# A change to a kernel

A Trainium2 kernel in raw Bass. Each change is traced through the code before it is run; then its result is given, and at the end why.

## The inputs

From the reference program:

~~~python
D_MODEL = 1024
BATCH = 1
SEQ = 256
DEPTH = 2
D_FF = 2816
NORM_EPS = 1e-6
LRU_WIDTH = 512
LRU_HEADS = 8
LRU_HEAD_DIM = LRU_WIDTH // LRU_HEADS
LRU_CONV_WIDTH = 4
LRU_C = 8.0
MLA_HEADS = 8
QK_NOPE_DIM = 64
QK_ROPE_DIM = 32
V_HEAD_DIM = 64
Q_LORA_RANK = 384
KV_LORA_RANK = 256
ROPE_THETA = 10000.0
Q_BLOCK = 128
CONV_CH = 512
CONV_WIDTH = 31
N_BRANCH = 3
IN_A = 2 * LRU_WIDTH
IN_B = Q_LORA_RANK + KV_LORA_RANK + QK_ROPE_DIM
IN_C = 2 * CONV_CH
IN_G = N_BRANCH * D_MODEL
D_IN = IN_A + IN_B + IN_C + IN_G
MAX_POS_OFFSET = 4096
HEAD_DIM = 64
FOX_HEADS = 4
NSA_HEADS = 8
NSA_KV_GROUPS = 2
DIL_HEADS = 4
MIX_WIDTH = (FOX_HEADS + NSA_HEADS + DIL_HEADS) * HEAD_DIM
DIL_PATTERNS = ((128, 1), (512, 4), (2048, 16))
ROPE_THETA_2 = 500000.0
ROPE_DIM = HEAD_DIM // 4
CMP_BLOCK = 32
CMP_STRIDE = 16
CMP_HIDDEN = 4 * HEAD_DIM
SEL_BLOCK = 64
SEL_TOPK = 16
NSA_WINDOW = 512
CONV_WIDTH_2 = 3
RMS_EPS = 1e-6
NEG_INF = -1e30
FORCE_SCORE = 1e9
N_IN = sum(IN_SPLITS)
def setup_inputs(seed=0):
    out = dict(first_inputs(seed))
    for name, value in second_inputs(seed + 1).items():
        if name != "x":
            out[name + "_2"] = value
    return out
def setup_inputs(seed=0):
    import zlib
    import numpy as np
    out = dict(_drawn_inputs(seed))
    spreads = {}
    factors = {'ffn1_norm': 3.328,
     'lru_b_gate': 32.303,
     'q_norm': 8.0,
     'kv_norm': 5.043,
     'conv_ln_g': 2.842,
     'ffn2_norm': 3.959,
     'b_nsa_gate_2': 8.0,
     'cmp_pos_k_2': 4.987,
     'conv_b_2': 4.937,
     'conv_ln_b': 5.925,
     'conv_b_out': 3.657}
    for name, (base, spread) in spreads.items():
        noise = np.random.default_rng([zlib.crc32(name.encode()), seed]).standard_normal(out[name].shape)
        drawn = base * np.exp(spread * noise) if base else spread * noise
        out[name] = __import__('jax').numpy.asarray(drawn.astype(out[name].dtype))
    for name, factor in factors.items():
        out[name] = (out[name] * factor).astype(out[name].dtype)
    return out
~~~

## The kernel

This version passes the check below. Parts that the changes do not touch are left out, as marked.

~~~python
import concourse.bass as bass
from concourse import mybir
from contextlib import ExitStack
import numpy as np
F32 = mybir.dt.float32
F32R = mybir.dt.float32r
I32 = mybir.dt.int32
ACT = mybir.ActivationFunctionType
ALU = mybir.AluOpType
AX = mybir.AxisListType
T = 256
P = 128
D = 1024
KT = D // P
DEPTH = 2
FF = 2816
FT = FF // P
HALF = FT // 2
BLOCK = P * P
RAW_SLOTS = 2
SPLIT_SLOTS = 4
AHEAD = 3
# ... lines 23 to 26 left out
RAW_UNITS1 = 2
# ... lines 28 to 31 left out
FFN_UNITS = [16] * FT + [HALF] * (2 * KT)
UNIT_ORDER1 = ([("pa", i) for i in range(4)]
               + [("pb", 0), ("pb", 1), ("lr", 0), ("pb", 2)]
               + [("pc", i) for i in range(4)]
               + [("uq", 0), ("uq", 2), ("uk", 0)]
               + [(kind, t) for kind in "ABC" for t in range(KT)]
               + [("O", i) for i in range(5)])
# ... lines 39 to 44 stand in the diff
QKV_HEADS, NOPE, ROPE, VD = 8, 64, 32, 64
MLA_SCALE = (NOPE + ROPE) ** -0.5
CONV_TAPS, LRU_TAPS = 31, 4
def columns(fields):
    at, out = 0, {}
# ... lines 50 to 59 left out
def first_steps():
# ... lines 61 to 73 left out
    for u in range(8):
        s.append(("B", u))
        if u == MU_AFTER:
# ... lines 77 to 89 stand in the diff
    def __init__(self, steps, freer=FREER, fixed=FIXED_BANK):
        self.mark, self.bank, self.freer = {}, {}, {}
        marks = 0
        self.freed_until, main, last, self.before = {"a": 0, "v": 0}, 0, {}, {}
        for kind, i in steps:
# ... lines 95 to 126 left out
        self.marks, self.last = marks, last
class Signal:
    def __init__(self, sem, per, ahead=0):
        self.sem, self.per, self.ahead = sem, per, ahead
# ... lines 131 to 138 left out
    last = {("lr", 0): ("li", 1), ("uq", 0): ("uq", 1), ("uq", 2): ("uq", 3), ("uk", 0): ("uv", 1)}
# ... lines 140 to 154 left out
KC, VC, NQ, KS, KW, FQ, FK, DQ, DK, FGATE = 0, 1, 2, 6, 7, 8, 10, 12, 14, 16
# ... lines 156 to 165 left out
MIX2_BESIDE = {0: [("R", 0), ("f", 8)], 1: [("win", 0), ("va", 0)], 2: [("win", 1), ("va", 1)], 3: [("win", 2), ("f", 4)], 4: [("win", 3)],
               5: [("win", 4), ("f", 5)], 7: [("ca", 0), ("cmp", 0)], 8: [("ca", 1), ("cmp", 1)], 9: [("ct", 0)],
# ... lines 168 to 174 stand in the diff
    values = lambda n: ("W" if n in LAST_OF_TILE else "V", n)
# ... lines 176 to 188 left out
WIN = 2 * 512 + 96
# ... lines 190 to 192 left out
UNITS2 = [8 if u == ("f", 8) else UNIT_BLOCKS2[u[0]] for u in UNIT_ORDER2] + FFN_UNITS
# ... lines 194 to 205 left out
CONST2, NCONST2 = columns([("perm", P), ("dil", 384), ("pick", FOX_HEADS * P), ("cmp_bias", 2 * SLOT), ("cmp_keep", 2 * SLOT),
# ... lines 207 to 212 stand in the diff
    with ExitStack() as ctx:
        def sbuf(name, shape, dt=F32, stack=ctx):
            return stack.enter_context(nc.sbuf_tensor(name, shape, dt))
        raw = sbuf("raw", [P, RAW_SLOTS, 16 * P])
        w_hi = sbuf("w_hi", [P, SPLIT_SLOTS, 16 * P], F32R)
        w_lo = sbuf("w_lo", [P, SPLIT_SLOTS, 16 * P], F32R)
        x = sbuf("x", [P, KT, T])
        h_hi = sbuf("h_hi", [P, KT, T], F32R)
        h_lo = sbuf("h_lo", [P, KT, T], F32R)
        const = sbuf("const", [P, NCONST])
        vec = sbuf("vec", [P, NVEC])
        scr = sbuf("scr", [P, KT, T])
        sq = sbuf("sq", [P, 2, T])
        acc = sbuf("acc", [P, T])
        std = sbuf("std", [P, T])
        rinv = sbuf("rinv", [P, T + 2])
# ... lines 229 to 242 left out
        with ExitStack() as phase:
# ... lines 244 to 250 left out
            conv = sbuf("conv", [P, 4, T], F32, phase)
            derived = sbuf("derived", [P, 64], F32, phase)
            probs1 = sbuf("probs1", [P, 2, 384], F32, phase)
            probs_t1 = sbuf("probs_t1", [P, 2, 384], F32, phase)
# ... lines 255 to 277 stand in the diff
        key_pe = q1[:, 5]
# ... lines 279 to 300 left out
        with ExitStack() as phase:
            feat = sbuf("feat", [P, 17, T], F32, phase)
            win = sbuf("win", [P, WIN], F32, phase)
# ... lines 304 to 309 left out
        banks = [ctx.enter_context(nc.psum_tensor(f"bank{b}", [P, 512], F32)) for b in range(8)]
        def col(name, n=0, at=VEC1, rows=slice(0, P)):
            return vec[rows, at[name] + n:at[name] + n + 1]
        def signal(name, per=0, ahead=0):
            return Signal(ctx.enter_context(nc.semaphore(name)), per, ahead)
# ... lines 315 to 320 left out
        class Work:
# ... lines 322 to 326 left out
            def out(self, group):
                return banks[self.g.bank[group]] if group in self.g.bank else None
            def done(self, layer, group, more=0):
                return self.done_sem(layer, self.g.mark[group] + more)
            def bank_free(self, layer, group):
                before = self.g.before[group]
                wrapped = before is None
                before = before or self.g.last[self.g.bank[group]]
                who, n = self.g.freer[before]
                s = self.freed[who]
                return s(layer, n - s.per) if wrapped else s(layer, n)
# ... lines 338 to 349 left out
            def freed_sem(self, group):
                return self.freed[self.g.freer[group][0]].sem
            def taken(self, layer, group, more=0):
                who, n = self.g.freer[group]
                return self.freed[who](layer, n + more)
        work1 = Work("1", layer_steps1())
# ... lines 356 to 373 left out
        n1 = Norms("1", 3, 3)
# ... lines 375 to 382 left out
        rate_ready = signal("rate_ready", 1)
# ... lines 384 to 412 stand in the diff
        m_hi_ready = signal("m_hi_ready", KT)
        m_split = signal("m_split", KT)
        max_ready = signal("max_ready", QKV_HEADS)
# ... lines 416 to 422 stand in the diff
        n2 = Norms("2", 4, 2)
# ... lines 424 to 454 left out
        hid2_made = signal("hid2_made", FT)
# ... lines 456 to 461 stand in the diff
                sp.wait_ge(stream.lo_ready.sem, more + (s - RAW_SLOTS + 1))
            sp.dma_start(raw[:, s % RAW_SLOTS, 0:n], src).then_inc(stream.raw_full[s % RAW_SLOTS].sem, 16)
        def split_hi(act, s, more=0, half=0):
            n, before = stream.units[s] * P, s - SPLIT_SLOTS
            act.wait_ge(stream.raw_full[s % RAW_SLOTS].sem, half * 16 + 16 * (s // RAW_SLOTS + 1))
# ... lines 467 to 473 stand in the diff
                act.wait_ge(stream.raw_full[s % RAW_SLOTS].sem, 16 * (s // RAW_SLOTS + 1))
                act.wait_ge(*work.done_sem(l, mark))
            at = slice(half * half_n, (half + 1) * half_n)
            act.activation(w_hi[:, s % SPLIT_SLOTS, at], raw[:, s % RAW_SLOTS, at],
                           ACT.Copy).then_inc(stream.hi_ready.sem if half else half_hi_ready.sem, 1)
        def split_lo_part(dve, l, s, half):
            half_n = stream.units[s] * P // 2
            at = slice(half * half_n, (half + 1) * half_n)
            if half:
                dve.wait_ge(stream.hi_ready.sem, s + 1)
            else:
                dve.wait_ge(*half_hi_ready(l, 2))
            last = dve.tensor_tensor(w_lo[:, s % SPLIT_SLOTS, at], raw[:, s % RAW_SLOTS, at],
                                     w_hi[:, s % SPLIT_SLOTS, at].bitcast(F32), ALU.subtract)
# ... lines 488 to 495 stand in the diff
            pe.wait_ge(stream.lo_ready.sem, more + (s + 1))
        class Splitter:
            def __init__(self, one, units):
                self.one, self.next, self.units = one, 0, units
            def until(self, s):
                while self.next <= min(s, self.units - 1):
                    self.one(self.next)
                    self.next += 1
        def product(pe, out, s, block, x_hi, x_lo, start, stop, skip=False):
            hi = w_hi[:, s % SPLIT_SLOTS, block * P:block * P + P]
            lo = w_lo[:, s % SPLIT_SLOTS, block * P:block * P + P]
            pe.matmul(out, hi, x_hi, start=start, stop=False, skip_group_check=skip)
            pe.matmul(out, hi, x_lo, start=False, stop=False, skip_group_check=skip)
            return pe.matmul(out, lo, x_hi, start=False, stop=stop, skip_group_check=skip)
# ... lines 510 to 528 left out
        def by_tiles(pe, work, l, groups, tile_ready, tile_used=None, stat_after=None, stat=None):
            outs = [(work.out(g)[:, half * T:half * T + T], s, half) for g, s in groups for half in range(2)]
            for k in range(KT):
# ... lines 532 to 540 left out
                if tile_used is not None and k < KT - 1:
# ... lines 542 to 547 stand in the diff
            pe.matmul(out, x_hi, hi, start=start, stop=False)
            pe.matmul(out, x_lo, hi, start=False, stop=False)
            return pe.matmul(out, x_hi, lo, start=False, stop=stop)
        def norm_pe(pe, work, nm, l, n, tokens=False):
            pe.wait_ge(*nm.sq_summed(l, KT * n + KT))
            pe.wait_ge(*work.bank_free(l, ("stat", n)))
# ... lines 554 to 570 left out
        def norm_act_root(act, work, nm, l, n, into, width=T, loaded=False):
# ... lines 572 to 577 left out
        def gain1(l, n, t):
            return const[:, bass.ds(t + (CONST["gain1"] + KT * (3 * l + n)), 1)]
# ... lines 580 to 591 left out
        def true_high(act, nm, l, gain, work, last_raw, beside=None):
            for t in range(KT):
                if t == KT // 2 and beside is not None:
                    beside()
                act.wait_ge(*nm.x_scaled(l, t + 1))
                act.wait_ge(*(nm.raw_used(l, t + 1) if t < KT - 1 else work.done(l, last_raw)))
                act.activation(h_hi[:, t], scr[:, t], ACT.Identity, scale=gain(t)).then_inc(nm.true_hi_ready.sem, 1)
# ... lines 599 to 618 left out
        def ffn_pe(pe, work, nm, l, w, at, n, m, hidden, raw_units):
# ... lines 620 to 629 left out
            def opening_unit(j):
                s = at + j
                pe.wait_ge(stream.hi_ready.sem, s + 1)
                for half in range(2):
                    for k in range(KT):
                        if j == 0 and half == 0:
                            pe.wait_ge(*nm.h_ready(l, KT * m + k + 1))
                        out, block = banks[j][:, half * T:half * T + T], slice((half * KT + k) * P, (half * KT + k + 1) * P)
# ... lines 638 to 784 left out
        def load_loop(sp, src, at, count, skip=0):
# ... lines 786 to 813 left out
        def softmax_act_exp(act, probs, row, parity, ready, signal_):
# ... lines 815 to 817 left out
            act.activation(probs[:, parity, P:384], probs[:, parity, P:384], ACT.Exp,
                           bias=row[:, 8 * parity + 1:8 * parity + 2],
# ... lines 820 to 830 left out
        def softmax_act_norm(act, probs, row, parity, ready, signal_):
            act.wait_ge(*ready)
            act.activation(probs[:, parity, 0:P], probs[:, parity, 0:P], ACT.Identity,
                           scale=row[:, 8 * parity + 4:8 * parity + 5])
            act.activation(probs[:, parity, P:384], probs[:, parity, P:384], ACT.Identity,
                           scale=row[:, 8 * parity + 5:8 * parity + 6]).then_inc(signal_.sem, 1)
        UNIT_OF = {u: n for n, u in enumerate(UNIT_ORDER1)}
        for u, same in ((("lr", 1), ("lr", 0)), (("li", 0), ("lr", 0)), (("li", 1), ("lr", 0)), (("uq", 1), ("uq", 0)),
                        (("uq", 3), ("uq", 2)), (("uk", 1), ("uk", 0)), (("uv", 0), ("uk", 0)), (("uv", 1), ("uk", 0))):
            UNIT_OF[u] = UNIT_OF[same]
# ... lines 841 to 846 stand in the diff
            weights_ready(pe, at1 + 1)
            by_tiles(pe, work, l, [(("pa", i), at1 + i) for i in range(2)], lambda k: n1.h_ready(l, KT + k + 1), n1.raw_used,
                     3, lambda: norm_pe(pe, work, n1, l, 1))
            weights_ready(pe, at1 + 2)
            by_tiles(pe, work, l, [(("pa", 2), at1 + 2)], lambda k: n1.true_ready(l, k + 1))
            for kind, i in STEPS1[3:]:
# ... lines 853 to 855 left out
                if kind in ("stat_lat", "stat_mu", "stat_ln"):
                    if kind == "stat_lat":
                        pe.wait_ge(*work.taken(l, ("pb", 2)))
# ... lines 859 to 872 left out
                if kind == "S":
                    pe.wait_ge(*q_ready(l, i // 2 + 1))
                    if i == 0:
                        pe.wait_ge(*key_rope_ready(l, 1))
                        pe.wait_ge(*work.taken(l, ("uk", 1)))
# ... lines 878 to 882 left out
                if kind == "V":
                    pe.wait_ge(*work.taken(l, ("T", 2 * i + 1)))
                    pe.wait_ge(*work.bank_free(l, g))
                    if i == 0:
                        pe.wait_ge(*work.taken(l, ("uv", 1)))
                    for e in range(2):
                        h = 2 * i + e
                        last = values_pe(pe, out[64 * e:64 * e + 64, 0:T],
# ... lines 891 to 933 stand in the diff
                    for half, k in order:
# ... lines 935 to 939 left out
        def lam_root_act(act, l):
            act.wait_ge(*lam_ready(l, 1))
            act.activation(derived[:, 28:32], derived[:, 24:28], ACT.Exp, scale=-1.0).then_inc(lam_exp.sem, 1)
        def mixer1_act(act, l, split):
            work, at1 = work1, LAYER1_AT[l] + MIX1_AT
            for kind, i in EVAC1:
# ... lines 946 to 958 stand in the diff
                        t, src = 2 * i + half, out[:, half * T:half * T + T]
                        if t < 5:
                            act.activation(scr[:, t], src, ACT.Square, bias=col("b_pb", t))
# ... lines 962 to 964 left out
                    last.then_inc(work.freed_sem(g), 1)
                    if i == 1:
                        act.preload_act_table_set(SIGMOID)
                    if i == 2:
                        act.wait_ge(*ratio_ready(l, 1))
                        act.activation(r_g[:], r_g[:], ACT.Exp, scale=0.5).then_inc(root_ready.sem, 1)
                elif kind == "stat_lat":
                    split.until(at1 + UNIT_OF["pc", 0] + AHEAD)
                    act.wait_ge(*work.done(l, g))
                    act.activation(lat_acc[:, 0:T], out[:, 0:T], ACT.Ln, scale=1.0 / 384, bias=eps_col)
# ... lines 975 to 984 stand in the diff
                        act.wait_ge(*work.taken(l, ("pc", i - 2)))
                    act.activation(gate[:, i % 2], out[:, T:2 * T], ACT.Sigmoid, bias=col("b_pc", 4 + i)).then_inc(sig_ready.sem, 1)
                elif kind == "pa":
                    if i < RAW_UNITS1:
                        act.wait_ge(*work.taken(l, g))
                        act.activation(pad_r[:, i, LRU_TAPS - 1:], pad_r[:, i, LRU_TAPS - 1:], ACT.Identity, bias=col("b_pa", i))
                        act.activation(gelu[:, i], gelu[:, i], ACT.Gelu_apprx_tanh, bias=col("b_pa", 4 + i)).then_inc(pa_ready.sem, 1)
                    else:
                        act.wait_ge(*work.done(l, g))
                        act.activation(pad_r[:, i, LRU_TAPS - 1:], out[:, 0:T], ACT.Identity, bias=col("b_pa", i))
                        act.activation(gelu[:, i], out[:, T:2 * T], ACT.Gelu_apprx_tanh,
                                       bias=col("b_pa", 4 + i)).then_inc(work.freed_sem(g), 1)
                elif kind == "uq":
                    if i == 0:
                        act.wait_ge(*key_turned(l, 1))
                        act.activation(k1[64:96], key_pe[64:96].unsqueeze(1).to_broadcast([32, QKV_HEADS, T]),
                                       ACT.Copy).then_inc(key_rope_ready.sem, 1)
# ... lines 1002 to 1013 left out
                elif kind in ("lr", "li"):
                    act.wait_ge(*work.done(l, g))
                    into, bias = (r_g, "lru_br") if kind == "lr" else (i_g, "lru_bi")
# ... lines 1017 to 1019 left out
                    last.then_inc(work.freed_sem(g), 1)
                    if g == ("li", 1):
# ... lines 1022 to 1029 left out
                        act.drain()
                        act.activation(ratio, r_g[:], ACT.Ln, scale=-2.0, bias=tiny_col)
# ... lines 1032 to 1037 stand in the diff
                    act.wait_ge(*work.done(l, g))
# ... lines 1039 to 1047 stand in the diff
                    if n >= 2:
                        act.wait_ge(*merge_step(l, n - 1))
                    last = act.activation(gate[:, i % 2], out[:, 0:T], ACT.Tanh, scale=0.5,
                                          bias=derived[:, BRANCH_VEC[kind] + i:BRANCH_VEC[kind] + i + 1])
                    if kind == "C":
                        act.activation(y_b[:, i % 2], out[:, T:2 * T], ACT.Identity,
# ... lines 1054 to 1062 stand in the diff
                    act.activation(std[:], out[:, 0:T], ACT.Ln, scale=1.0 / 512, bias=eps_col)
                    act.drain().then_inc(work.freed_sem(g), 1)
                    act.activation(std[:], std[:], ACT.Exp, scale=-0.5).then_inc(ln_std.sem, 1)
# ... lines 1066 to 1074 stand in the diff
                elif kind == "O":
                    if i == 2:
# ... lines 1077 to 1106 left out
            yield
# ... lines 1108 to 1114 stand in the diff
                for pair, j in ((pair, j) for pair in range(2) for j in range(CONV_TAPS)):
# ... lines 1116 to 1128 left out
            def low_merged(i):
                dve.wait_ge(*m_hi_ready(l, i + 1))
                dve.tensor_tensor(m_lo[:, i], merged[:, i], m_hi[:, i].bitcast(F32), ALU.subtract).then_inc(m_split.sem, 1)
            def convolve(n):
                for _ in range(n):
                    next(tap, None)
# ... lines 1135 to 1141 stand in the diff
                        lam = vec[:, VEC1["lam"]:VEC1["lam"] + 4]
                        dve.tensor_scalar(derived[:, 36:40], lam, -1.0, None, ALU.mult)
# ... lines 1144 to 1150 stand in the diff
                        dve.drain()
                        dve.tensor_tensor(derived[:, 40:44], derived[:, 40:44], derived[:, 36:40], ALU.add)
# ... lines 1153 to 1161 stand in the diff
                    for j in range(LRU_TAPS):
                        w = col("lru_w", LRU_TAPS * i + j)
                        if j == 0:
                            dve.tensor_scalar(xa[:, i], pad_r[:, i, 0:T], w, col("lru_b", i), ALU.mult, ALU.add)
                        else:
                            dve.drain()
# ... lines 1168 to 1176 stand in the diff
                    dve.tensor_tensor(i_g[:], i_g[:], xa[:], ALU.mult)
                elif kind == "pb" and i == 2:
                    dve.drain()
                    dve.wait_ge(*root_ready(l, 1))
                    dve.tensor_tensor(i_g[:], i_g[:], r_g[:], ALU.mult)
                    dve.drain()
                    for t in range(4):
                        dve.tensor_tensor_scan(xa[:, t], a_t[:, t], i_g[:, t], 0.0, ALU.mult, ALU.add)
                    dve.drain()
                    dve.tensor_tensor(xa[:], xa[:], gelu[:], ALU.mult).then_inc(ya_made.sem, 1)
                elif kind == "stat_lat":
                    split.until(at1 + UNIT_OF["pc", 0] + AHEAD)
                    dve.wait_ge(*lat_std(l, 1))
                    for t in range(5):
                        gain = col("q_norm", t) if t < 3 else col("kv_norm", t - 3)
# ... lines 1192 to 1201 stand in the diff
                                             ALU.add, ALU.mult).then_inc(work.freed_sem(g), 1)
# ... lines 1203 to 1210 left out
                elif kind == "uq":
# ... lines 1212 to 1218 left out
                    dve.tensor_tensor(b, view[96:128], trig1[96:128].unsqueeze(1).to_broadcast([32, 2, T]),
                                      ALU.mult).then_inc(work.freed_sem(g), 1)
# ... lines 1221 to 1223 left out
                elif kind in ("uk", "uv"):
                    convolve(TAPS_AT[kind])
                elif kind == "S":
# ... lines 1227 to 1237 stand in the diff
                        dve.wait_ge(*gate_ready(l, i + 1))
# ... lines 1239 to 1245 stand in the diff
                            low_merged(i - 1)
                        dve.wait_ge(*work.taken(l, g))
                        dve.scalar_tensor_tensor(sq[:, i % 2], gate[:, i % 2], 1.0, y_b[:, i % 2], ALU.add, ALU.mult)
                    else:
                        dve.wait_ge(*gate_ready(l, KT + i + 1))
                        dve.scalar_tensor_tensor(sq[:, i % 2], gate[:, i % 2], 1.0, out[:, T:2 * T], ALU.add,
                                                 ALU.mult).then_inc(work.freed_sem(g), 1)
                    dve.drain()
                    dve.tensor_tensor(merged[:, i], merged[:, i], sq[:, i % 2], ALU.add).then_inc(merge_step.sem, 1)
# ... lines 1255 to 1265 stand in the diff
                    dve.drain()
                    dve.tensor_tensor(conv[:], conv[:], std[:].unsqueeze(1).to_broadcast([P, 4, T]),
                                      ALU.subtract).then_inc(centred.sem, 1)
# ... lines 1269 to 1272 left out
                elif kind == "O":
                    dve.wait_ge(*work.done(l, g))
# ... lines 1275 to 1277 left out
                    dve.drain().then_inc(work.freed_sem(g), 1)
# ... lines 1279 to 1286 left out
        def head2(n):
# ... lines 1288 to 1295 left out
            q, k, at, bias = (FQ, FK, 0, fox_bias[:, head]) if kind == "fox" else (DQ, DK, 256, c2("dil", width=384))
# ... lines 1297 to 1644 left out
            dve.drain().then_inc(work2.freed_sem(("O", i)), 1)
# ... lines 1646 to 1781 left out
        def packed(w, units, at, l, count=1):
# ... lines 1783 to 1785 left out
        block = ctx.enter_context(nc.Block())
# ... lines 1787 to 1837 left out
        def _(act):
# ... lines 1839 to 1847 left out
            for l in range(DEPTH):
                at = LAYER1_AT[l]
                split.until(at + FFN_AHEAD - 1)
                norm_act_root(act, work1, n1, l, 0, rinv)
# ... lines 1852 to 1858 stand in the diff
                split.until(at + FFN1_AT + FFN_AHEAD - 1)
                norm_act_root(act, work1, n1, l, 2, rinv)
# ... lines 1861 to 1956 left out
        for half in range(2):
# ... lines 1958 to 1965 left out
    pa, pb, pc, pg = np.split(w, [1024, 1696, 2720], axis=1)
    key = np.concatenate([np.zeros((D, 64), w.dtype), pe_swapped(pb[:, 640:672])], axis=1)
    lat = np.concatenate([pb[:, 0:640], key], axis=1)
    uq = i["w_uq"][l].reshape(384, QKV_HEADS, NOPE + ROPE)
    uq = np.concatenate([uq[..., :NOPE], pe_swapped(uq[..., NOPE:])], axis=-1)
    ukv = i["w_ukv"][l].reshape(256, QKV_HEADS, NOPE + VD)
    uk = np.ascontiguousarray(ukv[..., :NOPE]).reshape(256, -1)
    uv = np.ascontiguousarray(ukv[..., NOPE:]).reshape(256, -1)
# ... lines 1974 to 1982 left out
    for kind, n in UNIT_ORDER1:
# ... lines 1984 to 1995 left out
        elif kind in branches:
# ... lines 1997 to 2027 left out
    freq, phase = np.zeros((P, 1)), np.zeros((P, 1))
# ... lines 2029 to 2057 left out
    for kind, n in UNIT_ORDER2:
        if kind == "f":
            out.append(tiles_of(tiles, F_TILES[n]))
        elif kind in ("va", "vb"):
            out.append(unit(tile_blocks((va if kind == "va" else vb)[512 * n:512 * n + 512])))
        elif kind in ("ca", "cmp"):
# ... lines 2064 to 2125 left out
~~~

## The check

Each version is built for the chip and then run in the instruction-level simulator with its race detector on. The run must end, and the outputs must be finite and agree with the reference within bounds. A version can fail by a data race, a semaphore race, a deadlock, NaN or inf, wrong values, a read of memory that it has not written, or a refusal by the build. The simulator fills memory that was never written with NaN and refuses most reads of bytes that still belong to an earlier tile.

## Change 1, to the kernel above

~~~diff
--- before.py
+++ after.py
@@ -39,6 +39,7 @@
 UNIT_BLOCKS1 = dict(pa=16, pb=16, lr=8, pc=16, uq=12, uk=16, A=12, B=12, C=12, O=16)
 MIX1_UNITS = [8 if u in (("O", 3), ("O", 4)) else UNIT_BLOCKS1[u[0]] for u in UNIT_ORDER1]
 UNITS1 = FFN_UNITS + MIX1_UNITS + FFN_UNITS
+PARTED1 = [dict(lr=0, uq=0, uk=0, A=8, B=8, C=8).get(u[0], n) for u, n in zip(UNIT_ORDER1, MIX1_UNITS)]
 MIX1_AT = len(FFN_UNITS)
 FFN1_AT = MIX1_AT + len(MIX1_UNITS)
 assert len(UNITS1) % SPLIT_SLOTS == 0
@@ -77,13 +78,18 @@
             s.append(("stat_mu", 0))
         if u == LN_AFTER:
             s.append(("stat_ln", 0))
-    return s + [("C", t) for t in range(8)] + [("O", i) for i in range(5)]
-MU_AFTER, LN_AFTER = 4, 6
+    for t in range(8 + GATES_AHEAD):
+        if t < 8:
+            s.append(("Cg", t))
+        if t >= GATES_AHEAD:
+            s.append(("C", t - GATES_AHEAD))
+    return s + [("O", i) for i in range(5)]
+MU_AFTER, LN_AFTER, GATES_AHEAD = 6, 7, 2
 STEPS1 = first_steps()
-EVAC1 = list(STEPS1)
+EVAC1 = [g for g in STEPS1 if g[0] != "Cg"]
 EVAC1.remove(("stat_lat", 0))
 EVAC1.insert(EVAC1.index(("pc", 0)), ("stat_lat", 0))
-FREER = dict(pb="a", pc="v", pa="a", stat_lat="a", uq="v", uk="a", uv="a", lr="a", li="a", S="v", T="a", V="v",
+FREER = dict(pb="a", pc="v", pa="a", stat_lat="a", uq="v", uk="a", uv="a", lr="a", li="a", S="v", T="a", V="a",
              A="v", C="a", B="v", O="v", stat_mu="v", stat_ln="a", stat="a", up="v", down="v") | {("pa", 0): "v", ("pa", 1): "v"}
 FIXED_BANK = dict(stat_lat=7, stat_mu=7, stat_ln=7, stat=7, T=6, V=7)
 class Groups:
@@ -168,7 +174,7 @@
                10: [("f", 6), ("c2", 0)], 11: [("cum", 0)], 12: [("SC", 0), ("f", 7)], 13: [("cum", 1), ("R", 6)],
                14: [("R", 7), ("TC", 0)], 16: [("J", 0)], 17: [("K", 0)], 18: [("K", 1)], 20: [("J", 1)], 21: [("K", 2)], 23: [("K", 3)],
                25: [("K", 4)], 27: [("K", 5)]}
-NOT_ON_PE = ("win",)
+NOT_ON_PE = ("win", "Cg")
 PROBS2 = 4
 def second_steps():
     s = list(MIX2_FIRST)
@@ -207,6 +213,7 @@
                            ("own", NSA_HEADS)])
 NVEC = max(NVEC1, NVEC2)
 ALL_UNITS = UNITS1 * DEPTH + UNITS2 * DEPTH
+PARTED = (FFN_UNITS + PARTED1 + FFN_UNITS) * DEPTH + UNITS2 * DEPTH
 LAYER1_AT = [l * len(UNITS1) for l in range(DEPTH)]
 LAYER2_AT = [DEPTH * len(UNITS1) + l * len(UNITS2) for l in range(DEPTH)]
 def build(nc, io):
@@ -255,23 +262,17 @@
             row1 = sbuf("row1", [P, 16], F32, phase)
             with ExitStack() as early:
                 lat = sbuf("lat", [P, 5, T], F32, early)
-                lat_hi = sbuf("lat_hi", [P, 5, T], F32R, early)
-                lat_lo = sbuf("lat_lo", [P, 5, T], F32R, early)
-            cv_hi = sbuf("cv_hi", [P, 4, T], F32R, phase)
-            cv_lo = sbuf("cv_lo", [P, 4, T], F32R, phase)
-            o1_hi = sbuf("o1_hi", [P, 4, T], F32R, phase)
-            o1_lo = sbuf("o1_lo", [P, 4, T], F32R, phase)
+                w_lat = sbuf("w_lat", [P, 22 * P], F32, early)
+            o1 = sbuf("o1", [P, 4, T], F32, phase)
+            sbuf("rest", [P, 3, 4, T], F32, phase)
             pad_r = sbuf("pad_r", [P, 4, T + LRU_TAPS - 1], F32, phase)
             gelu = sbuf("gelu", [P, 4, T], F32, phase)
             xa = sbuf("xa", [P, 4, T], F32, phase)
             a_t = sbuf("a_t", [P, 4, T], F32, phase)
             i_g = sbuf("i_g", [P, 4, T], F32, phase)
+            w_whole = sbuf("w_whole", [P, SPLIT_SLOTS * 4 * P], F32, phase)
             with ExitStack() as early:
-                xa_hi = sbuf("xa_hi", [P, 4, T], F32R, early)
-                xa_lo = sbuf("xa_lo", [P, 4, T], F32R, early)
                 r_g = sbuf("r_g", [P, 4, T], F32, early)
-            ya_hi = sbuf("ya_hi", [P, 4, T], F32R, phase)
-            ya_lo = sbuf("ya_lo", [P, 4, T], F32R, phase)
             gate = sbuf("gate", [P, 2, T], F32, phase)
             y_b = sbuf("y_b", [P, 2, T], F32, phase)
         rope_t = a_t[:].rearrange("p (e f) t -> p e (f t)", e=2)
@@ -384,29 +385,22 @@
         pa_ready = signal("pa_ready", RAW_UNITS1)
         lat_std = signal("lat_std", 1)
         lat_normed = signal("lat_normed", 1)
-        lat_hi_ready = signal("lat_hi_ready", 1)
-        lat_split = signal("lat_split", 1)
         key_turned = signal("key_turned", 1)
         key_rope_ready = signal("key_rope_ready", 1)
         q_nope_ready = signal("q_nope_ready", 4)
         q_ready = signal("q_ready", 4)
         sig_ready = signal("sig_ready", 4)
         xa_ready = signal("xa_ready", 1)
-        xa_hi_ready = signal("xa_hi_ready", 1)
-        xa_split = signal("xa_split", 1)
         decay_ready = signal("decay_ready", 1)
         ratio_ready = signal("ratio_ready", 1)
         root_ready = signal("root_ready", 1)
         ya_made = signal("ya_made", 1)
-        ya_hi_ready = signal("ya_hi_ready", 1)
-        ya_split = signal("ya_split", 1)
         conv_ready = signal("conv_ready", 1)
         centred = signal("centred", 1)
         centred_sq = signal("centred_sq", 1)
         ln_std = signal("ln_std", 1)
         ln_made = signal("ln_made", 1)
-        cv_hi_ready = signal("cv_hi_ready", 1)
-        cv_split = signal("cv_split", 1)
+        cv_made = signal("cv_made", 1)
         gate_ready = signal("gate_ready", 16)
         merge_step = signal("merge_step", 24)
         x_mixed = signal("x_mixed", KT)
@@ -416,7 +410,6 @@
         exp_ready = signal("exp_ready", QKV_HEADS)
         sums_ready = signal("sums_ready", QKV_HEADS)
         probs_ready = signal("probs_ready", QKV_HEADS)
-        o_hi_ready = signal("o_hi_ready", 4)
         work2 = Work("2", layer_steps2(), FREER2, FIXED_BANK2)
         stream = Stream(ALL_UNITS, [(work1, l, mark) for l in range(DEPTH) for mark in used_marks1(work1.g.mark)]
                         + [(work2, l, mark) for l in range(DEPTH) for mark in used_marks2(work2.g.mark)])
@@ -456,6 +449,20 @@
         silu2_ready = signal("silu2_ready", FT)
         hid2_hi_ready = signal("hid2_hi_ready", FT)
         hid2_ready = signal("hid2_ready", FT)
+        LAT_BLOCKS = 10
+        def unit_kind(s):
+            return UNIT_ORDER1[s % len(UNITS1) - MIX1_AT]
+        def whole_part(s, block, blocks):
+            unit = unit_kind(s)
+            if unit == ("uk", 0):
+                return scr[:].rearrange("p k t -> p (k t)")[:, block * P:(block + blocks) * P]
+            if unit == ("uq", 2) and block >= LAT_BLOCKS:
+                return sq[:, 0, (block - LAT_BLOCKS) * P:(block - LAT_BLOCKS + blocks) * P]
+            if unit[0] == "uq":
+                at = block + (12 if unit[1] else 0)
+                return w_lat[:, at * P:(at + blocks) * P]
+            at = (4 * (s % SPLIT_SLOTS) if PARTED[s] else 0) + block
+            return w_whole[:, at * P:(at + blocks) * P]
         def load_unit(sp, s, src, more=0):
             n = stream.units[s] * P
             if s >= RAW_SLOTS:
@@ -467,7 +474,16 @@
             if before >= 0:
                 work, l, mark = stream.used[before]
                 act.wait_ge(*work.done_sem(l, more + mark))
-            act.activation(w_hi[:, s % SPLIT_SLOTS, 0:n], raw[:, s % RAW_SLOTS, 0:n], ACT.Copy).then_inc(stream.hi_ready.sem, 1)
+            parted = PARTED[s] * P
+            if parted:
+                last = act.activation(w_hi[:, s % SPLIT_SLOTS, 0:parted], raw[:, s % RAW_SLOTS, 0:parted], ACT.Copy)
+            if parted < n:
+                count = (n - parted) // P
+                cut = LAT_BLOCKS if unit_kind(s) == ("uq", 2) else count
+                last = act.activation(whole_part(s, 0, cut), raw[:, s % RAW_SLOTS, parted:parted + cut * P], ACT.Copy)
+                if cut < count:
+                    last = act.activation(whole_part(s, cut, count - cut), raw[:, s % RAW_SLOTS, parted + cut * P:n], ACT.Copy)
+            last.then_inc(stream.hi_ready.sem, 1)
         def split_hi_part(act, s, half):
             n, half_n, (work, l, mark) = stream.units[s] * P, stream.units[s] * P // 2, stream.used[s - SPLIT_SLOTS]
             if half == 0:
@@ -488,8 +504,11 @@
             if half:
                 last.then_inc(stream.lo_ready.sem, 1)
         def split_lo(dve, s, more=0):
-            n = stream.units[s] * P
+            n = PARTED[s] * P
             dve.wait_ge(stream.hi_ready.sem, more + (s + 1))
+            if n == 0:
+                dve.sem_inc(stream.lo_ready.sem, 1)
+                return
             dve.tensor_tensor(w_lo[:, s % SPLIT_SLOTS, 0:n], raw[:, s % RAW_SLOTS, 0:n],
                               w_hi[:, s % SPLIT_SLOTS, 0:n].bitcast(F32), ALU.subtract).then_inc(stream.lo_ready.sem, 1)
         def weights_ready(pe, s, more=0):
@@ -542,6 +561,8 @@
                     last.then_inc(tile_used.sem, 1)
                 if k == stat_after:
                     stat()
+        def whole_product(pe, out, s, block, y, start, stop):
+            return pe.matmul(out, whole_part(s, block, 1), y, start=start, stop=stop)
         def tokens_product(pe, out, s, at, width, x_hi, x_lo, start, stop):
             hi = w_hi[:, s % SPLIT_SLOTS, at:at + width]
             lo = w_lo[:, s % SPLIT_SLOTS, at:at + width]
@@ -841,6 +862,7 @@
         BRANCH_VEC = dict(A=0, C=16, B=8)
         O_TILES = [(0, 1), (2, 3), (4, 5), (6,), (7,)]
         LAST_OUTPUTS = ("O", 3), ("O", 4)
+        LAST_GATES = ("C", 6), ("C", 7)
         def mixer1_pe(pe, l):
             work, at1 = work1, LAYER1_AT[l] + MIX1_AT
             work.wait_banks_free(pe, l, [("pa", i) for i in range(3)])
@@ -891,43 +913,45 @@
                                          [v1[:, m, h * VD:(h + 1) * VD] for m in range(2)], probs_t1, e)
                     last.then_inc(work.done_sem.sem, 1)
                     continue
-                weights_ready(pe, s)
-                pe.wait_ge(*work.bank_free(l, g))
+                if kind == "Cg":
+                    weights_ready(pe, at1 + UNIT_OF["C", i])
+                    pe.wait_ge(*work.bank_free(l, ("C", i)))
+                    for k in range(KT):
+                        product(pe, work.out(("C", i))[:, 0:T], at1 + UNIT_OF["C", i], k, h_hi[:, k], h_lo[:, k], k == 0, k == KT - 1)
+                    continue
+                if kind != "C":
+                    weights_ready(pe, s)
+                    pe.wait_ge(*work.bank_free(l, g))
                 if kind in ("pb", "pc", "pa"):
                     for half in range(2):
                         for k in range(KT):
                             last = product(pe, out[:, half * T:half * T + T], s, half * KT + k, h_hi[:, k], h_lo[:, k],
                                            k == 0, k == KT - 1)
                 elif kind == "uq":
-                    pe.wait_ge(*lat_split(l, 1))
+                    pe.wait_ge(*lat_normed(l, 1))
                     for half in range(2):
                         for k in range(3):
-                            last = product(pe, out[:, half * T:half * T + T], s, 6 * (i % 2) + 3 * half + k, lat_hi[:, k],
-                                           lat_lo[:, k], k == 0, k == 2)
+                            last = whole_product(pe, out[:, half * T:half * T + T], s, 6 * (i % 2) + 3 * half + k, lat[:, k], k == 0, k == 2)
                 elif kind == "uk":
                     for half in range(2):
                         for k in range(2):
-                            last = product(pe, out[:, half * T:half * T + T], s, 4 * i + 2 * half + k, lat_hi[:, 3 + k],
-                                           lat_lo[:, 3 + k], k == 0, k == 1)
+                            last = whole_product(pe, out[:, half * T:half * T + T], s, 4 * i + 2 * half + k, lat[:, 3 + k], k == 0, k == 1)
                 elif kind == "uv":
                     for k in range(2):
-                        last = tokens_product(pe, out[:, 0:512], s, 8 * P + 512 * k, 512, lat_hi[:, 3 + k, i * P:(i + 1) * P],
-                                              lat_lo[:, 3 + k, i * P:(i + 1) * P], k == 0, k == 1)
+                        last = pe.matmul(out[:, 0:512], lat[:, 3 + k, i * P:(i + 1) * P], whole_part(s, 8 + 4 * k, 4), start=k == 0, stop=k == 1)
                 elif kind in ("lr", "li"):
-                    pe.wait_ge(*xa_split(l, 1))
+                    pe.wait_ge(*xa_ready(l, 1))
                     for half in range(2):
                         t = 2 * i + half
-                        last = product(pe, out[:, half * T:half * T + T], s, (4 if kind == "li" else 0) + t, xa_hi[:, t],
-                                       xa_lo[:, t], True, True)
+                        last = whole_product(pe, out[:, half * T:half * T + T], s, (4 if kind == "li" else 0) + t, xa[:, t], True, True)
                 elif kind in ("A", "C", "B"):
-                    for k in range(KT):
+                    for k in range(KT if kind != "C" else 0):
                         product(pe, out[:, 0:T], s, k, h_hi[:, k], h_lo[:, k], k == 0, k == KT - 1)
-                    y_hi, y_lo = dict(A=(ya_hi, ya_lo), B=(o1_hi, o1_lo), C=(cv_hi, cv_lo))[kind]
                     if i == 0:
-                        pe.wait_ge(*(ya_split(l, 1) if kind == "A" else cv_split(l, 1) if kind == "C"
-                                     else work.taken(l, ("V", 3))))
+                        pe.wait_ge(*(ya_made(l, 1) if kind == "A" else cv_made(l, 1) if kind == "C" else work.taken(l, ("V", 3))))
                     for k in range(4):
-                        last = product(pe, out[:, T:2 * T], s, KT + k, y_hi[:, k], y_lo[:, k], k == 0, k == 3)
+                        y = dict(A=xa, B=o1, C=conv)[kind][:, k]
+                        last = whole_product(pe, out[:, T:2 * T], s, k, y, k == 0, k == 3)
                 elif kind == "O":
                     halves_, late = range(len(O_TILES[i])), KT - 1 if i == 0 else KT
                     order = [(half, k) for half in halves_ for k in range(late)] + [(half, k) for half in halves_ for k in range(late, KT)]
@@ -946,13 +970,10 @@
                 g = (kind, i)
                 out = work.out(g)
                 late = kind in ("lr", "li", "A", "B")
-                if g in UNIT_OF and not late and g not in LAST_OUTPUTS:
+                if g in UNIT_OF and not late and g not in LAST_OUTPUTS and g not in LAST_GATES:
                     split.until(at1 + UNIT_OF[g] + AHEAD)
                 if g == ("pa", 0):
                     lam_root_act(act, l)
-                if g == ("pb", 0):
-                    act.wait_ge(*xa_ready(l, 1))
-                    act.activation(xa_hi[:], xa[:], ACT.Copy).then_inc(xa_hi_ready.sem, 1)
                 if kind == "pb":
                     act.wait_ge(*work.done(l, g))
                     for half in range(2):
@@ -975,10 +996,6 @@
                     act.activation(lat_acc[:, T:2 * T], out[:, T:2 * T], ACT.Ln, scale=1.0 / 256, bias=eps_col)
                     act.drain().then_inc(work.freed_sem(g), 1)
                     act.activation(lat_acc, lat_acc, ACT.Exp, scale=-0.5).then_inc(lat_std.sem, 1)
-                    act.wait_ge(*lat_normed(l, 1))
-                    act.activation(lat_hi[:], lat[:], ACT.Copy).then_inc(lat_hi_ready.sem, 1)
-                    act.wait_ge(*ya_made(l, 1))
-                    act.activation(ya_hi[:], xa[:], ACT.Copy).then_inc(ya_hi_ready.sem, 1)
                 elif kind == "pc":
                     act.wait_ge(*work.done(l, g))
                     if i >= 2:
@@ -1032,6 +1049,8 @@
                         act.drain()
                         act.activation(r_g[:], r_g[:], ACT.Ln, scale=-1.0, bias=ones[:, 0:1]).then_inc(decay_ready.sem, 1)
                 elif kind == "S":
+                    if i >= 2:
+                        split.until(at1 + UNIT_OF["A", i - 2] + AHEAD)
                     softmax_act_exp(act, probs1, row1, i % 2, max_ready(l, i + 1), exp_ready)
                     softmax_act_norm(act, probs1, row1, i % 2, sums_ready(l, i + 1), probs_ready)
                 elif kind == "T":
@@ -1039,9 +1058,11 @@
                     if i >= 2:
                         act.wait_ge(*work.done(l, ("V", i // 2 - 1)))
                     act.activation(probs_t1[:, i % 2, :], out[:, 0:384], ACT.Copy).then_inc(work.freed_sem(g), 1)
+                    if i + 2 >= QKV_HEADS:
+                        split.until(at1 + UNIT_OF["A", i] + AHEAD)
                 elif kind == "V":
                     act.wait_ge(*work.done(l, g))
-                    act.activation(o1_hi[:, i], out[:, 0:T], ACT.Copy).then_inc(o_hi_ready.sem, 1)
+                    act.activation(o1[:, i], out[:, 0:T], ACT.Copy).then_inc(work.freed_sem(g), 1)
                 elif kind in ("A", "B", "C"):
                     n = "ABC".index(kind) * KT + i
                     act.wait_ge(*work.done(l, g))
@@ -1054,9 +1075,12 @@
                                        bias=col("b_pw", i)).then_inc(work.freed_sem(g), 1)
                         act.wait_ge(*merge_step(l, n + 1))
                         act.activation(m_hi[:, i], merged[:, i], ACT.Copy).then_inc(m_hi_ready.sem, 1)
+                        if g in LAST_GATES:
+                            split.until(at1 + UNIT_OF[g] + AHEAD)
                     else:
                         last.then_inc(gate_ready.sem, 1)
-                        split.until(at1 + UNIT_OF[g] + AHEAD)
+                        if kind == "B":
+                            split.until(at1 + UNIT_OF[g] + AHEAD)
                 elif kind == "stat_ln":
                     act.preload_act_table_set(LOG_EXP)
                     act.wait_ge(*work.done(l, g))
@@ -1066,9 +1090,8 @@
                     act.preload_act_table_set(SILU)
                     act.wait_ge(*ln_made(l, 1))
                     for t in range(4):
-                        act.activation(conv[:, t], conv[:, t], ACT.Silu, scale=col("ln_g", t), bias=col("ln_b", t))
-                    act.drain()
-                    act.activation(cv_hi[:], conv[:], ACT.Copy).then_inc(cv_hi_ready.sem, 1)
+                        last = act.activation(conv[:, t], conv[:, t], ACT.Silu, scale=col("ln_g", t), bias=col("ln_b", t))
+                    last.then_inc(cv_made.sem, 1)
                 elif kind == "stat_mu":
                     act.wait_ge(*centred(l, 1))
                     act.activation(i_g[:], conv[:], ACT.Square).then_inc(centred_sq.sem, 1)
@@ -1108,7 +1131,7 @@
         def log1p_series(dve, e, out, s, s2):
             for _ in log1p_steps(dve, e, out, s, s2):
                 pass
-        TAPS_AT = dict(pc=4, uq=1, uk=2, uv=2, S=2, A=7, B=12)
+        TAPS_AT = dict(pc=4, uq=0, uk=0, uv=0, S=2, A=7, B=12)
         def mixer1_dve(dve, l, split):
             work, at1 = work1, LAYER1_AT[l] + MIX1_AT
             def taps():
@@ -1135,7 +1158,7 @@
             for kind, i in EVAC1:
                 g = (kind, i)
                 out = work.out(g)
-                if g in UNIT_OF and kind not in ("A", "B") and g not in LAST_OUTPUTS:
+                if g in UNIT_OF and kind not in ("A", "B", "C") and g not in LAST_OUTPUTS:
                     split.until(at1 + UNIT_OF[g] + AHEAD)
                 if kind == "pa":
                     if i == 0:
@@ -1144,7 +1167,13 @@
                         dve.drain()
                         dve.tensor_tensor(derived[:, 24:28], derived[:, 36:40], lam, ALU.max).then_inc(lam_ready.sem, 1)
                         dve.tensor_scalar(derived[:, 0:24], vec[:, VEC1["b_gate"]:VEC1["b_gate"] + 24], 0.5, None, ALU.mult)
-                    if i == 1:
+                    if i == 0:
+                        split.until(at1 + UNIT_OF["pb", 1])
+                        for t in range(RAW_UNITS1):
+                            raw_out = work.out(("pa", t))
+                            dve.wait_ge(*work.done(l, ("pa", t)))
+                            dve.tensor_tensor(pad_r[:, t, LRU_TAPS - 1:], raw_out[:, 0:T], rinv[:, 0:T], ALU.mult)
+                            dve.tensor_tensor(gelu[:, t], raw_out[:, T:2 * T], rinv[:, 0:T], ALU.mult).then_inc(work.freed_sem(("pa", t)), 1)
                         dve.wait_ge(*lam_exp(l, 1))
                         log1p_series(dve, derived[:, 28:32], derived[:, 40:44], derived[:, 44:48], derived[:, 48:52])
                         dve.tensor_scalar(derived[:, 36:40], derived[:, 36:40], 0.0, None, ALU.max)
@@ -1153,9 +1182,6 @@
                         dve.drain()
                         dve.tensor_scalar(derived[:, 32:36], derived[:, 40:44], -8.0, None, ALU.mult).then_inc(rate_ready.sem, 1)
                     if i < RAW_UNITS1:
-                        dve.wait_ge(*work.done(l, g))
-                        dve.tensor_tensor(pad_r[:, i, LRU_TAPS - 1:], out[:, 0:T], rinv[:, 0:T], ALU.mult)
-                        dve.tensor_tensor(gelu[:, i], out[:, T:2 * T], rinv[:, 0:T], ALU.mult).then_inc(work.freed_sem(g), 1)
                         dve.wait_ge(*pa_ready(l, i + 1))
                     else:
                         dve.wait_ge(*work.taken(l, g))
@@ -1168,9 +1194,6 @@
                             last = dve.scalar_tensor_tensor(xa[:, i], pad_r[:, i, j:j + T], w, xa[:, i], ALU.mult, ALU.add)
                     if i == 3:
                         last.then_inc(xa_ready.sem, 1)
-                elif kind == "pb" and i == 0:
-                    dve.wait_ge(*xa_hi_ready(l, 1))
-                    dve.tensor_tensor(xa_lo[:], xa[:], xa_hi[:].bitcast(F32), ALU.subtract).then_inc(xa_split.sem, 1)
                 elif g == ("li", 1):
                     dve.wait_ge(*decay_ready(l, 1))
                     dve.tensor_tensor(r_g[:], ratio, r_g[:], ALU.subtract).then_inc(ratio_ready.sem, 1)
@@ -1192,10 +1215,6 @@
                         r = lat_acc[:, 0:T] if t < 3 else lat_acc[:, T:2 * T]
                         last = dve.scalar_tensor_tensor(lat[:, t], lat[:, t], gain, r, ALU.mult, ALU.mult)
                     last.then_inc(lat_normed.sem, 1)
-                    dve.wait_ge(*lat_hi_ready(l, 1))
-                    dve.tensor_tensor(lat_lo[:], lat[:], lat_hi[:].bitcast(F32), ALU.subtract).then_inc(lat_split.sem, 1)
-                    dve.wait_ge(*ya_hi_ready(l, 1))
-                    dve.tensor_tensor(ya_lo[:], xa[:], ya_hi[:].bitcast(F32), ALU.subtract).then_inc(ya_split.sem, 1)
                 elif kind == "pc":
                     dve.wait_ge(*sig_ready(l, i + 1))
                     dve.scalar_tensor_tensor(glu[:, i, CONV_TAPS - 1:], out[:, 0:T], col("b_pc", i), gate[:, i % 2],
@@ -1227,11 +1246,10 @@
                     if i >= 2:
                         dve.wait_ge(*work.done(l, ("T", i - 2)))
                     softmax_dve_max(dve, work, l, g, MLA_SCALE, causal, probs1, row1, i % 2, max_ready)
+                    if i >= 2:
+                        split.until(at1 + UNIT_OF["A", i - 2] + AHEAD)
                     convolve(TAPS_AT[kind])
                     softmax_dve_sums(dve, row1, i % 2, exp_ready(l, i + 1), sums_ready)
-                elif kind == "V":
-                    dve.wait_ge(*o_hi_ready(l, i + 1))
-                    dve.tensor_tensor(o1_lo[:, i], out[:, 0:T], o1_hi[:, i].bitcast(F32), ALU.subtract).then_inc(work.freed_sem(g), 1)
                 elif kind in ("A", "B", "C"):
                     if kind == "A":
                         convolve(TAPS_AT[kind])
@@ -1239,7 +1257,8 @@
                         dve.scalar_tensor_tensor(merged[:, i], gate[:, i % 2], 1.0, out[:, T:2 * T], ALU.add,
                                                  ALU.mult).then_inc(work.freed_sem(g), 1)
                         dve.drain().then_inc(merge_step.sem, 1)
-                        split.until(at1 + UNIT_OF[g] + AHEAD)
+                        if i + 2 >= QKV_HEADS:
+                            split.until(at1 + UNIT_OF[g] + AHEAD)
                         continue
                     if kind == "C":
                         if i:
@@ -1255,11 +1274,10 @@
                     if kind == "B":
                         split.until(at1 + UNIT_OF[g] + AHEAD)
                         convolve(TAPS_AT[kind] if i < MU_AFTER - 1 else 4 * CONV_TAPS)
-                        if i == KT - 1:
-                            dve.wait_ge(*cv_hi_ready(l, 1))
-                            dve.tensor_tensor(cv_lo[:], conv[:], cv_hi[:].bitcast(F32), ALU.subtract).then_inc(cv_split.sem, 1)
                     if g == ("C", KT - 1):
                         low_merged(KT - 1)
+                    if kind == "C":
+                        split.until(at1 + UNIT_OF[g] + AHEAD)
                 elif kind == "stat_mu":
                     dve.wait_ge(*work.done(l, g))
                     dve.tensor_scalar(std[:], out[:, 0:T], 1.0 / 512, None, ALU.mult).then_inc(work.freed_sem(g), 1)
@@ -1852,7 +1870,9 @@
                 act.preload_act_table_set(SILU)
                 ffn_act(act, l, 0, at, (l, 1), split)
                 norm_act_root(act, work1, n1, l, 1, rinv)
-                true_high(act, n1, l, lambda t: gain1(l, 1, t), work1, ("pa", RAW_UNITS1 - 1))
+                true_high(act, n1, l, lambda t: gain1(l, 1, t), work1, ("pa", RAW_UNITS1 - 1),
+                          lambda: split.until(at + MIX1_AT + UNIT_OF["pb", 0]))
+                split.until(at + MIX1_AT + UNIT_OF["pb", 1])
                 act.wait_ge(*vec_full(l, 16))
                 mixer1_act(act, l, split)
                 act.drain().then_inc(vec_free.sem, 1)
~~~

### Trace

**Step 1. Hunks in order.**
- `PARTED1` / `PARTED`: blocks per unit that still get a hi/lo pair. lr, uq, uk have 0; A, B, C have 8 of 12.
- Steps: `("Cg", t)` runs up to two ahead of `("C", t)`. `MU_AFTER` and `LN_AFTER` become 6 and 7. V is freed by "a".
- SBUF: the hi/lo copies of lat, cv, o1, xa and ya go. `w_lat`, `o1`, `rest` and `w_whole` come.
- Signals: `lat_hi_ready`, `lat_split`, `xa_split`, `ya_split`, `cv_split`, `o_hi_ready` and their partners go; `cv_made` comes.
- `whole_part`, `split_hi`, `split_lo`: fp32 weights go to `scr`, `sq`, `w_lat` or `w_whole`.
- PE: single fp32 matmuls; Cg opens the gate half of a C bank.
- ACT: removed copies take with them the waits on `xa_ready`, `lat_normed` and `ya_made`. V writes `o1`. Splits move.
- DVE: removed low parts; pa 0 and pa 1 are evacuated together; splits and taps move.
- Layer loop: `true_high` gets a `beside` split, then a split until pb 1.

**Step 2. The lat region.** `lat` is 5 KiB and `w_lat` is 22·128·4 = 11264 B, together 16 KiB. After `early` closes, `o1` (4 KiB) and `rest` (12 KiB) cover the same 16 KiB, so `o1` lies on `lat[:, 0:4]`. Can ACT write `o1[:, 0]` while PE still reads `lat`? ACT waits `work.done(l, ("V", 0))`, and PE's V 0 waits `work.taken(l, ("uv", 1))`, behind the last latent matmul. Ordered. uq 0 fills blocks 0..11, uq 2 fills 12..21, and its last two go to `sq[:, 0]`, exactly 256 columns. uk's 16 blocks fill all 2048 columns of `scr`.

**Step 3. `w_whole`.** It holds 16 blocks. lr (`PARTED` 0) takes 0..7. A, B and C take four at `4 * (s % SPLIT_SLOTS)`, max 15. Reuse goes through the slot's `done_sem` wait. `unit_kind` is asked only where `parted < n`, so never for an FFN or layer-2 unit. In bounds.

**Step 4. fp32 operands of matmul.** Both sides of `whole_product` are F32 SBUF and the output is 256 columns in one bank. The uv form writes 512 columns, one full bank. Legal.

**Step 5. xa.** lr and li now read `xa` directly, and DVE overwrites it by the scan at pb 2. The scan follows `root_ready`. ACT raises that after `ratio_ready`, itself behind `decay_ready` and the evacuation of li 1. PE's reads are therefore finished. A reads `xa` after `ya_made`. This one is closed.

**Step 6. r_g against gate.** Before, `xa_hi`, `xa_lo`, `r_g` sat at bytes 0, 4096, 8192 of the region, and after `early` closed `ya_hi`, `ya_lo`, `gate`, `y_b` sat at 0, 4096, 8192, 10240. Now `w_whole` stays outside and `r_g` (4096 B) is alone in `early`; `gate` (2048 B) and `y_b` (2048 B) follow at its start. So `gate[:, 0]` is `r_g[:, 0]`, as before. What used to order them?

The last reader of `r_g` is DVE at pb 2: `dve.wait_ge(*root_ready(l, 1))`, then `dve.tensor_tensor(i_g[:], i_g[:], r_g[:], ALU.mult)`. The first writer of `gate` is ACT at pc 0: `act.activation(gate[:, i % 2], ..., ACT.Sigmoid, ...)`. The old ACT code at stat_lat, which EVAC1 puts just before pc 0, held `act.wait_ge(*ya_made(l, 1))`. `ya_made` comes from DVE after the scans, so it closed the pair. It is deleted, as is `lat_normed`, which DVE raises later still.

**Step 7. Is there another path from that DVE read to ACT's pc 0?** ACT after raising `root_ready` does this:
- stat_lat: `split.until(8 + 3 = 11)`, with pa 0..3 = 0..3, pb 0 = 4, pb 1 = 5, lr = 6, pb 2 = 7, pc 0 = 8.
- `split_hi(11)` waits for its raw slot, whose load needs `lo_ready` for units 0..9 only (s − RAW_SLOTS + 1 = 10). DVE made unit 9 at the lr steps (until 9) and unit 10 at the top of pb 2, before the multiply. Slot 3 was last held by unit 7, a PE completion for pb 2.
- `work.done` of stat_lat: PE waits `taken(pb, 2)`, an ACT free, and a bank-7 free, whose earlier stat user is also freed by "a".
- pc 0: only `work.done(l, g)`; the wait on `taken(pc, i - 2)` starts at i = 2. PE's pc 0 needs unit 8's low part, already made, and its bank. Which bank that is stands in left-out lines, but the recent holders lr, li and pb are all freed by "a"; only pa 0 and pa 1 are "v", and they precede the multiply.

No printed wait carries DVE's multiply to ACT's write. The engines run independently and synchronise only through semaphores, as the Trainium skill's architecture overview states, so program position on ACT gives no order. PE lines 859 to 872 are left out and could hold another wait, but none is printed. pc 1 likewise writes `gate[:, 1]` over `r_g[:, 1]` unprotected.

**Step 8. `dve.sem_inc` on `lo_ready`.** Unit 12 raises the count with no data instruction. Unit 11's subtract is the previous increment. Could the bare increment land first? The PSUM page of the Trainium skill warns that a sequencer-only increment need not wait for prior engine work. Whether this call is of that class is not printed, so this stays a secondary doubt.

**Step 9. Cg and deadlock.** PE order is Cg0, Cg1, Cg2, C0, Cg3, C1, ..., Cg7, C5, C6, C7. Cg2 needs unit C2, which DVE makes at the end of B7 (until B7 + 3 = C2). Cg3 needs C3, made at the end of C0, and C0 precedes Cg3. Cg7 needs C7, made at the end of C4, and C4 precedes Cg7. ACT makes the high part of C3 at the top of C0 and of C7 at the top of C4. No cycle. Cg waits the bank of its own C, and the gate half finishes accumulating before the other half starts.

**Step 10. Early splits.** The `beside` call does unit 4 after pa 0's products; units 0..2 low suffice for its load. Unit 5 needs units 0..3, which DVE has made by pa 0's first `until(3)`. DVE waits pa 0 and pa 1 done only after that. No cycle appears. The S splits replace those of A i − 2; the S/A interleaving is left out.

**Step 11. conv.** `cv_made` follows the last Silu, and PE's C 0 waits on it. The taps number 124; pc 12, S 16, A 56 and 12 at each of B 0 to B 4 exceed that, so conv is complete before stat_mu.

**Step 12. Weighing.** The missing edge in steps 6 and 7 is independent of values and met in layer 0 at pc 0. The bare increment is weaker. Values would probably come out right on a likely timing, since the multiply is short, but a race detector asks for an order. The forecast is an unordered DVE read of `r_g` against ACT's write of `gate`, with left-out PE lines as the remaining uncertainty.

Verdict before the run: it fails with a data race (chance of passing: 32 in 100).

### Result

The version failed with a data race.

~~~text
RaceCondition: Single-core race (core 0)
WRITE(gate) without proper synchronization with prior op READ(r_g) which is DVE instruction #191, but this WRITE is only synchronized with DVE instructions through #188.
Prior Instruction I-14176 : DVE TensorTensor wait:S[root_ready]>=1 out=[dt.float32@i_g_set:[[1024, 128], [1, 1024]]] in=[dt.float32@i_g_set:[[1024, 128], [1, 1024]], dt.float32@r_g_set:[[1024, 128], [1, 1024]]] op=AluOpType.mult 
Current Instruction I-10464 : ACT Activation wait:S[group_done_1]>=206 out=[dt.float32@gate_set:[[512, 128], [1, 256]]] in=[dt.float32@bank3_set+256:[[512, 128], [1, 256]], dt.float32@vec_set+10:[[505, 128], [1, 1]], 1, 0] func=ActivationFunctionType.Sigmoid  update:S[sig_ready]++1
~~~

## Trying a fix

Steps 6 and 7 found this: DVE #191 (I-14176) is pb 2's multiply reading `r_g`; ACT's I-10464 is a pc Sigmoid writing `gate`, ordered only through DVE #188. Restoring ACT's deleted `lat_normed` wait covers #191 and the later `lat_acc` reads.

~~~diff
--- before.py
+++ after.py
@@ -997,4 +997,5 @@
                     act.drain().then_inc(work.freed_sem(g), 1)
                     act.activation(lat_acc, lat_acc, ACT.Exp, scale=-0.5).then_inc(lat_std.sem, 1)
+                    act.wait_ge(*lat_normed(l, 1))
                 elif kind == "pc":
                     act.wait_ge(*work.done(l, g))
~~~

DVE raises `lat_normed` after the pb 2 multiply and the scans, so ACT's pc 0 and pc 1 writes to `gate` follow the reads of `r_g`. No cycle arises: DVE needs only `root_ready`, `lat_std` and high parts through unit 11, all supplied by ACT before the wait. The remaining risk is a second fault in the moved splits, the bare increments of `lo_ready` or the Cg steps, which the first stop hid. Chance of passing: 72 in 100.

The patched version passed the check.

The pass confirms that the restored wait supplies the missing order and adds no deadlock; no chip ran the patched version. The patch cures the fault with more order than this pair needs: ACT also waits for the scans, the `ya_made` product and the latent normalisation, losing their overlap with `pc` 0. A new signal on the multiply, awaited before `pc` 0, would order this pair with less. That the `lat_acc` reads needed cover is not shown.

## Why change 1 failed

Before the change, `gate` and `r_g` already overlapped, and ACT's `stat_lat` branch held waits on `lat_normed` and `ya_made`. They served the copies, but also ordered the reuse of the bytes. The deciding rule is in the message and in the Trainium skill's overview: engines are ordered only through semaphores, and unsynchronised access to one memory is a real hazard. A chip could therefore multiply by sigmoid values; whether its timing ever does so is not run.

The trace in hindsight. The forecast was right, by the reported cause. Steps 6 and 7 decided it. Step 7 is false in one detail: "Slot 3 was last held by unit 7". `MIX1_AT` is 22 + 16 = 38, and each layer of the first block has 120 units, so unit 11 uses slot 49 % 4 = 1. Unit 7 as the previous holder is right, and the conclusion stands. Step 7 also leaned on left-out PE lines and on an unseen bank assignment; the message settles that neither supplied the edge. Step 12's remark that values would probably come out right was a guess and is not run. Step 8's doubt about the bare `dve.sem_inc` is not settled for change 1, whose run stopped at the first fault: the patched version keeps that line and passes, but there ACT waits for `lat_normed`, which DVE raises after unit 11's subtract, before it makes unit 12, and DVE's bare increment waits for that.

To carry over. When a change removes a copy between engines, list the waits removed with it and check every reuse of bytes that they may have ordered, within one buffer or between two that overlap: a wait for the copy's input may also have been the only order between the last access to the old contents and the first write of the new.
